# A change to a kernel

A Trainium2 kernel in Tile. Each change is traced through the code before it is run; then its result is given, and at the end why.

## The inputs

From the reference program:

~~~python
D_MODEL = 2048
BATCH = 1
SEQ = 256
DEPTH = 1
N_Q_HEADS = 16
N_KV_HEADS = 2
HEAD_DIM = 64
Q_PER_KV = N_Q_HEADS // N_KV_HEADS
WINDOW = 128
BLOCK = 128
ATTN_WIDTH = N_Q_HEADS * HEAD_DIM
KV_WIDTH = N_KV_HEADS * HEAD_DIM
SSM_GROUP = 16
SSM_GROUPS = 32
SSM_WIDTH = SSM_GROUP * SSM_GROUPS
SSM_STATE = 64
DT_MIN = 0.001
DT_MAX = 0.1
D_FF = 5632
CONV_WIDTH = 3
RMS_EPS = 1e-6
IN_COLS = ATTN_WIDTH + 2 * KV_WIDTH + SSM_WIDTH + 2 * D_MODEL
SPLIT_POINTS = (ATTN_WIDTH, ATTN_WIDTH + KV_WIDTH, ATTN_WIDTH + 2 * KV_WIDTH,
                ATTN_WIDTH + 2 * KV_WIDTH + SSM_WIDTH,
                ATTN_WIDTH + 2 * KV_WIDTH + SSM_WIDTH + D_MODEL)
NEG_BIG = -1e30
kernel_name = "hybrid_swa_s5_convffn_block"
~~~

The reference program's inputs, by name, type and shape:

~~~text
x: float32 [1, 256, 2048]
attn_norm_g: float32 [1, 2048]
w_in: float32 [1, 2048, 5888]
b_in: float32 [1, 5888]
attn_sinks: float32 [1, 16]
ssm_a_re: float32 [1, 32, 64]
ssm_a_im: float32 [1, 32, 64]
ssm_log_dt: float32 [1, 32]
ssm_b_re: float32 [1, 32, 64, 16]
ssm_b_im: float32 [1, 32, 64, 16]
ssm_c_re: float32 [1, 32, 16, 64]
ssm_c_im: float32 [1, 32, 16, 64]
ssm_d: float32 [1, 512]
w_glu: float32 [1, 512, 1024]
b_glu: float32 [1, 1024]
w_branch_attn: float32 [1, 1024, 2048]
w_branch_ssm: float32 [1, 512, 2048]
w_out: float32 [1, 2048, 2048]
ffn_norm_g: float32 [1, 2048]
w_up: float32 [1, 2048, 11264]
conv_w: float32 [1, 3, 5632]
conv_b: float32 [1, 5632]
w_down: float32 [1, 5632, 2048]
final_norm_g: float32 [2048]
~~~

## The kernel

This version passes the check below.

~~~python
import math
from contextlib import ExitStack
import concourse.bass as bass
import concourse.tile as tile
from concourse import mybir
from concourse._compat import with_exitstack
F32 = mybir.dt.float32
F32R = mybir.dt.float32r
I32 = mybir.dt.int32
AF = mybir.ActivationFunctionType
ALU = mybir.AluOpType
AX = mybir.AxisListType
P = 128
T = 256
NK = 16
D_MODEL = 2048
D_FF = 5632
NFF = D_FF // P
EPS = 1e-6
NJ = 16
LOOK = 5
TAIL = 3
WARM = 12
UNIT_NS = 2621.0
SLACK = 6300.0
G_COLS = {"ag": (0, 16), "fg": (16, 16), "fin": (32, 16)}
P_COLS = {}
_o = 0
for _n, _w in (("are", 16), ("aim", 16), ("ldt", 16), ("bin", 46), ("bglu", 8), ("d", 4), ("cb", 44), ("cw", 132),
               ("sink", 16)):
    P_COLS[_n] = (_o, _w)
    _o += _w
NPAR = _o
SLOPES = [2.0 ** (-8.0 * (h + 1) / 16.0) for h in range(16)]
LOG2E = 1.4426950408889634
MAGIC = 1.5 * 2.0 ** 23
def _pieces(v, n, bits):
    out = []
    for _ in range(n - 1):
        e = math.floor(math.log2(abs(v)))
        q = 2.0 ** (e - bits + 1)
        p = math.floor(v / q) * q
        out.append(p)
        v -= p
    out.append(v)
    return out
TWO_PI = _pieces(2.0 * math.pi, 5, 9)
LN2 = _pieces(math.log(2.0), 2, 14)
def _blocks():
    out = [("q0", NK, 4), ("kv", NK, 2), ("u", NK, 4), ("q1", NK, 4)]
    out += [(f"ga{c}", NK, 4) for c in range(4)]
    out += [(f"gs{c}", NK, 4) for c in range(4)]
    out += [(f"A{c}", 8, 4) for c in range(3)]
    out += [("glu0", 4, 4), ("glu1", 4, 4), ("A3", 8, 4)]
    out += [(f"S{c}", 4, 4) for c in range(4)]
    out += [(f"o{c}", NK, 4) for c in range(4)]
    out += [(f"up{c}", NK, 4) for c in range(22)]
    out += [(f"dn{c}", NFF, 4) for c in range(4)]
    return out
class Tally:
    ns = 0.0
def _free(ap):
    n = 1
    for d in ap.shape[1:]:
        n *= d
    return n
def dve_ns(name, a, k):
    o = k["out"] if "out" in k else a[0]
    n = _free(a[1]) if name == "tensor_reduce" else _free(o)
    rate = {"reciprocal": 6.3, "tensor_scalar": 0.53, "tensor_copy": 0.53, "memset": 0.3}.get(name, 1.042)
    return 70.0 + rate * n + (70.0 if n < 300 else 0.0)
def pe_ns(name, a, k):
    n = _free(a[0])
    return 2.5 + n * 0.4167 * (4 if name == "matmul" and a[1].dtype == F32 else 1)
class Counted:
    def __init__(self, engine, tally, cost):
        self._e, self._t, self._c = engine, tally, cost
    def __getattr__(self, name):
        fn = getattr(self._e, name)
        def call(*a, **k):
            self._t.ns += self._c(name, a, k)
            return fn(*a, **k)
        return call
@with_exitstack
def hybrid_block_kernel(
    ctx: ExitStack,
    tc: tile.TileContext,
    xT: bass.AP,
    xn: bass.AP,
    wst: bass.AP,
    gpar: bass.AP,
    par: bass.AP,
    cst: bass.AP,
    ssmb: bass.AP,
    ssmc: bass.AP,
    out: bass.AP,
):
    nc = tc.nc
    load_v, load_pe = Tally(), Tally()
    V, S, PE = Counted(nc.vector, load_v, dve_ns), nc.scalar, Counted(nc.tensor, load_pe, pe_ns)
    base = ctx.enter_context(tc.tile_pool(name="base", bufs=1))
    strm = ctx.enter_context(tc.tile_pool(name="strm", bufs=1))
    accp = ctx.enter_context(tc.tile_pool(name="accp", bufs=2, space=bass.MemoryType.PSUM))
    axp = ctx.enter_context(tc.tile_pool(name="axp", bufs=1, space=bass.MemoryType.PSUM))
    ctx.enter_context(tc.manual_schedule())
    def open_pool(name):
        cm = tc.tile_pool(name=name, bufs=1)
        return cm, cm.__enter__()
    def close_pool(cm):
        cm.__exit__(None, None, None)
    gp = base.tile([P, 48], F32, tag="gp", name="gp")
    pr = base.tile([P, NPAR], F32, tag="pr", name="pr")
    eps = base.tile([P, 1], F32, tag="eps", name="eps")
    ones = base.tile([P, P], F32, tag="ones", name="ones")
    ident = base.tile([P, P], F32, tag="ident", name="ident")
    rs = base.tile([P, T], F32, tag="rs", name="rs1")
    hb = base.tile([P, 40], F32, tag="hb", name="hb")
    Ah = base.tile([P, NK, T], F32R, tag="Ah", name="xgh")
    Al = base.tile([P, NK, T], F32R, tag="Al", name="xgl")
    mid_cm, mid = open_pool("mid")
    X = mid.tile([P, NK, T], F32, tag="tS", name="x_in")
    ath = mid.tile([P, 8, T], F32R, tag="ath", name="ath")
    atl = mid.tile([P, 8, T], F32R, tag="atl", name="atl")
    p1_cm, p1 = open_pool("p1")
    cs = p1.tile([P, 384], F32, tag="cs", name="cs")
    bT = p1.tile([P, 4, 2, P], F32, tag="bT", name="bT")
    cT = p1.tile([P, 2, NJ, 32], F32, tag="cT", name="cT")
    uY = p1.tile([P, 4, T], F32, tag="uY", name="uY")
    kvT = p1.tile([P, 2, T], F32, tag="kvT", name="kvT")
    vtok = p1.tile([P, 2, P], F32, tag="vtok", name="vtok")
    dist = cs
    def G(name, i):
        o = G_COLS[name][0]
        return gp[:, o + i : o + i + 1]
    def pcol(name, i=0, n=1):
        o = P_COLS[name][0]
        return pr[:, o + i : o + i + n]
    blocks = _blocks()
    units = []
    for name, K, m in blocks:
        kw = 1024 // (m * P)
        for k0 in range(0, K, kw):
            units.append((name, K, m, k0, kw))
    NU = len(units)
    raws = {}
    def load(u, parts=1):
        if u >= NU:
            return
        raws[u] = strm.tile([P, 1024], F32, tag="raw", name=f"raw{u}", bufs=4)
        n = 1024 // parts
        for i in range(parts):
            nc.sync.dma_start(raws[u][:, i * n : (i + 1) * n], wst[u, :, i * n : (i + 1) * n])
    prepped = {}
    def prep(i, parts=1):
        if i >= NU:
            return
        raw = raws.pop(i)
        hi = strm.tile([P, 1024], F32R, tag="whi", name=f"whi{i}", bufs=LOOK)
        lo = strm.tile([P, 1024], F32R, tag="wlo", name=f"wlo{i}", bufs=LOOK)
        n = 1024 // parts
        for j in range(parts):
            sl = slice(j * n, (j + 1) * n)
            S.copy(hi[:, sl], raw[:, sl])
            V.tensor_tensor(lo[:, sl], raw[:, sl], hi[:, sl].bitcast(F32), op=ALU.subtract)
        prepped[i] = (hi, lo)
        load(i + 4)
    def split(dh, dl, src):
        S.copy(dh, src)
        V.tensor_tensor(dl, src, dh.bitcast(F32), op=ALU.subtract)
    def bc(ap, n):
        return ap.unsqueeze(1).to_broadcast([P, n, ap.shape[-1]])
    def xg(k, gname):
        S.activation(Ah[:, k], X[:, k], AF.Identity, scale=G(gname, k))
        V.scalar_tensor_tensor(out=Al[:, k], in0=X[:, k], scalar=G(gname, k), in1=Ah[:, k].bitcast(F32),
                               op0=ALU.mult, op1=ALU.subtract)
    def rstd(ss, nm, v, y):
        S.activation(v, ss, AF.Identity, bias=eps, scale=1.0 / D_MODEL)
        S.activation(y, v, AF.Sqrt)
        V.reciprocal(y, y)
        V.tensor_tensor(nm, y, y, op=ALU.mult)
        V.scalar_tensor_tensor(out=nm, in0=nm, scalar=-0.5, in1=v, op0=ALU.mult, op1=ALU.mult)
        V.scalar_tensor_tensor(out=y, in0=nm, scalar=1.5, in1=y, op0=ALU.add, op1=ALU.mult)
    def fold(sq):
        V.tensor_tensor(sq[:, 0:2], sq[:, 0:2], sq[:, 2:4], op=ALU.add)
        V.tensor_tensor(sq[:, 0], sq[:, 0], sq[:, 1], op=ALU.add)
    V.memset(ones, 1.0)
    V.memset(eps, EPS)
    S.activation(hb[:, 0:1], eps, AF.Identity)
    nc.sync.dma_start(gp, gpar)
    nc.sync.dma_start(pr[:, 0:48], par[:, 0:48])
    nc.sync.dma_start(X[:, 0:1], xT[:, 0:1])
    load(0, 2)
    nc.sync.dma_start(X[:, 1:4], xT[:, 1:4])
    load(1)
    nc.sync.dma_start(X[:, 4:8], xT[:, 4:8])
    load(2)
    nc.sync.dma_start(X[:, 8:12], xT[:, 8:12])
    load(3)
    nc.sync.dma_start(X[:, 12:16], xT[:, 12:16])
    nc.sync.dma_start(pr[:, 48:], par[:, 48:])
    warm = axp.tile([P, P], F32, tag="at", name="warm", bufs=2)
    for i in range(WARM):
        PE.matmul(warm, ones, ones, start=True, stop=True)
    st = {}
    bq8 = base.tile([P, 8], F32, tag="bq8", name="bq8")
    def ev_u(acc):
        V.tensor_tensor(uY, acc, bc(rs, 4), op=ALU.mult)
        for i in range(4):
            S.activation(uY[:, i], uY[:, i], AF.Identity, bias=pcol("bin", i))
    def ev_kv(acc):
        V.tensor_tensor(kvT, acc, bc(rs, 2), op=ALU.mult)
        for i in range(2):
            S.activation(kvT[:, i], kvT[:, i], AF.Identity, bias=pcol("bin", 4 + i))
    def ev_q(b, acc):
        if b == 0:
            st["qT"] = p1.tile([P, 8, T], F32, tag="qT", name="qT")
        qT = st["qT"]
        d = qT[:, 4 * b : 4 * b + 4]
        V.scalar_tensor_tensor(out=d, in0=acc, scalar=0.125, in1=bc(rs, 4), op0=ALU.mult, op1=ALU.mult)
        for i in range(4 * b, 4 * b + 4):
            S.activation(qT[:, i], qT[:, i], AF.Identity, bias=bq8[:, i : i + 1])
    def ev_gate(dst, b, off, acc):
        d = dst[:, 4 * b : 4 * b + 4]
        V.tensor_tensor(d, acc, bc(rs, 4), op=ALU.mult)
        for i in range(4 * b, 4 * b + 4):
            S.activation(dst[:, i], dst[:, i], AF.Tanh, bias=hb[:, off + i : off + i + 1], scale=0.5)
    def g_norm1():
        s8 = p1.tile([P, 2, 4], F32, tag="s8", name="s8")
        ss = p1.tile([P, 2], F32, tag="ss1", name="ss1")
        v = p1.tile([P, 2], F32, tag="sv1", name="sv1")
        y = p1.tile([P, 2], F32, tag="sy1", name="sy1")
        t2 = p1.tile([P, 2], F32, tag="st1", name="st1")
        dg = p1.tile([P, 2, P], F32, tag="ot", name="dg")
        for h in range(2):
            for q in range(4):
                xq = st["xt"][:, h, 512 * q : 512 * q + 512]
                S.activation(xq, xq, AF.Square, accum_out=s8[:, h, q : q + 1])
            yield 1
        V.tensor_tensor(s8[:, :, 0:2], s8[:, :, 0:2], s8[:, :, 2:4], op=ALU.add)
        V.tensor_tensor(ss, s8[:, :, 0], s8[:, :, 1], op=ALU.add)
        yield 1
        rstd(ss, t2, v, y)
        V.tensor_scalar(hb[:, 0:32], pcol("bin", 14, 32), 0.5, None, op0=ALU.mult)
        V.tensor_scalar(hb[:, 32:40], pcol("bglu", 0, 8), 0.5, None, op0=ALU.mult)
        V.tensor_scalar(bq8, pcol("bin", 6, 8), 0.125, None, op0=ALU.mult)
        yield 1
        for h in range(2):
            S.activation(dg[:, h], ident, AF.Identity, scale=y[:, h : h + 1])
        yield 2
        ps = axp.tile([P, 2, P], F32, tag="at", name="rsb", bufs=2)
        for h in range(2):
            PE.matmul(ps[:, h], ones, dg[:, h], start=True, stop=True)
        yield 1
        S.copy(rs, ps.rearrange("p h t -> p (h t)"))
    def g_ssm():
        sp = p1.tile([P, 22, NJ], F32, tag="sp", name="sp")
        ki = p1.tile([P, NJ], I32, tag="ki", name="ki")
        E128 = p1.tile([P, 3, NJ], F32, tag="E128", name="E128")
        def t(i):
            return sp[:, i]
        def tt(o, a, b, op):
            V.tensor_tensor(o, a, b, op=op)
        def ts(o, a, s1, op0, s2=None, op1=None):
            if s2 is None:
                V.tensor_scalar(o, a, s1, None, op0=op0)
            else:
                V.tensor_scalar(o, a, s1, s2, op0=op0, op1=op1)
        def stt(o, a, s, b, op0, op1):
            V.scalar_tensor_tensor(out=o, in0=a, scalar=s, in1=b, op0=op0, op1=op1)
        def expo(dst, src, w0):
            xc, kf, r, q = t(w0), t(w0 + 1), t(w0 + 2), t(w0 + 3)
            yield ts(xc, src, -87.0, ALU.max, 88.0, ALU.min)
            yield ts(kf, xc, LOG2E, ALU.mult, MAGIC, ALU.add)
            yield ts(kf, kf, MAGIC, ALU.subtract)
            yield stt(r, kf, -LN2[0], xc, ALU.mult, ALU.add)
            yield stt(r, kf, -LN2[1], r, ALU.mult, ALU.add)
            yield ts(q, r, 1.0 / 5040.0, ALU.mult)
            for c in (1.0 / 720.0, 1.0 / 120.0, 1.0 / 24.0, 1.0 / 6.0, 0.5, 1.0):
                yield stt(q, q, c, r, ALU.add, ALU.mult)
            yield ts(ki, kf, 127.0, ALU.add, 2.0 ** 23, ALU.mult)
            yield stt(dst, q, 1.0, ki.bitcast(F32), ALU.add, ALU.mult)
        def angle():
            yield tt(th, aim, dt, ALU.mult)
            yield ts(n, th, 1.0 / (2.0 * math.pi), ALU.mult, MAGIC, ALU.add)
            yield ts(n, n, MAGIC, ALU.subtract)
            yield stt(r, n, -TWO_PI[0], th, ALU.mult, ALU.add)
            for pc in TWO_PI[1:]:
                yield stt(r, n, -pc, r, ALU.mult, ALU.add)
            yield ts(r, r, -3.1415925, ALU.max, 3.1415925, ALU.min)
        def recip_den():
            yield tt(t1, are, are, ALU.mult)
            yield tt(t2, aim, aim, ALU.mult)
            yield tt(t1, t1, t2, ALU.add)
            yield V.reciprocal(den, t1)
        def together(a, b, group):
            k = 0
            live = [a, b]
            while live:
                for c in list(live):
                    try:
                        next(c)
                    except StopIteration:
                        live.remove(c)
                k += 1
                if k % group == 0:
                    yield 1
        are, aim, ldt = pcol("are", 0, NJ), pcol("aim", 0, NJ), pcol("ldt", 0, NJ)
        dt, mag, th, n, r, sn, cn, sh, abr, abi, zr, zi, t1, t2, t3, t4, den, ar = [t(i) for i in range(18)]
        yield from together(expo(dt, ldt, 18), recip_den(), 5)
        tt(ar, are, dt, ALU.mult)
        yield from together(angle(), expo(mag, ar, 18), 5)
        S.activation(sn, r, AF.Sin)
        S.activation(sh, r, AF.Sin, scale=0.5)
        yield 1
        tt(abi, mag, sn, ALU.mult)
        tt(cn, sh, sh, ALU.mult)
        ts(cn, cn, -2.0, ALU.mult, 1.0, ALU.add)
        tt(t3, abi, are, ALU.mult)
        tt(abr, mag, cn, ALU.mult)
        tt(t2, abi, aim, ALU.mult)
        ts(abr, abr, 1.0, ALU.subtract)
        tt(t4, abr, aim, ALU.mult)
        tt(t1, abr, are, ALU.mult)
        tt(t3, t3, t4, ALU.subtract)
        tt(t1, t1, t2, ALU.add)
        tt(zi, t3, den, ALU.mult)
        tt(zr, t1, den, ALU.mult)
        yield 1
        E = base.tile([P, 2, NJ, P], F32, tag="X", name="E")
        V.memset(E[:, 0, :, 0:1], 1.0)
        V.memset(E[:, 1, :, 0:1], 0.0)
        V.tensor_copy(E[:, 0, :, 1:2], cn.unsqueeze(2))
        V.tensor_copy(E[:, 1, :, 1:2], sn.unsqueeze(2))
        L = 1
        while L < P:
            cnt = L if L < 64 else 63
            jn = min(NJ, 256 // L) if L < 64 else 2
            for j0 in range(0, NJ, jn):
                js = slice(j0, j0 + jn)
                a = p1.tile([P, 2, jn, cnt], F32, tag="T1", name=f"ea{L}_{j0}", bufs=2)
                b = p1.tile([P, 2, jn, cnt], F32, tag="T2", name=f"eb{L}_{j0}", bufs=2)
                lr = E[:, 0:1, js, L : L + 1].to_broadcast([P, 2, jn, cnt])
                li = E[:, 1:2, js, L : L + 1].to_broadcast([P, 2, jn, cnt])
                src = E[:, :, js, 1 : cnt + 1]
                if L == 64:
                    for j in range(jn):
                        S.activation(a[:, :, j], src[:, :, j], AF.Identity, scale=E[:, 0, j0 + j, L : L + 1])
                        S.activation(b[:, :, j], src[:, :, j], AF.Identity, scale=E[:, 1, j0 + j, L : L + 1])
                    yield 1
                else:
                    tt(a, src, lr, ALU.mult)
                    tt(b, src, li, ALU.mult)
                tt(E[:, 0, js, L + 1 : L + 1 + cnt], a[:, 0], b[:, 1], ALU.subtract)
                tt(E[:, 1, js, L + 1 : L + 1 + cnt], a[:, 1], b[:, 0], ALU.add)
                if L >= 8:
                    yield 1
            L *= 2
        er, ei = E[:, 0, :, 64], E[:, 1, :, 64]
        tt(t1, er, er, ALU.mult)
        tt(t2, ei, ei, ALU.mult)
        tt(E128[:, 0], t1, t2, ALU.subtract)
        tt(t1, er, ei, ALU.mult)
        ts(E128[:, 1], t1, 2.0, ALU.mult)
        ts(E128[:, 2], t1, -2.0, ALU.mult)
        yield 1
        while "consts" not in st:
            yield 1
        def z3(a):
            return a.unsqueeze(2).to_broadcast([P, NJ, 32])
        wa = p1.tile([P, NJ, 32], F32, tag="T1", name="cwa", bufs=2)
        wb = p1.tile([P, NJ, 32], F32, tag="T2", name="cwb", bufs=2)
        tt(wa, cT[:, 0], z3(zi), ALU.mult)
        tt(wb, cT[:, 1], z3(zi), ALU.mult)
        tt(cT[:, 0], cT[:, 0], z3(zr), ALU.mult)
        tt(cT[:, 1], cT[:, 1], z3(zr), ALU.mult)
        tt(cT[:, 0], cT[:, 0], wb, ALU.subtract)
        stt(cT[:, 1], cT[:, 1], -1.0, wa, ALU.mult, ALU.subtract)
        yield 1
        def bE(ri, j):
            return E[:, ri, j].unsqueeze(1).unsqueeze(1).to_broadcast([P, 2, 2, P])
        def pq_mm(j):
            c, i = j // 4, j % 4
            rows = slice(32 * i, 32 * i + 32)
            pq = axp.tile([P, 2, 2, P], F32, tag="pq", name=f"pq{j}")
            for ri in range(2):
                PE.matmul(pq[:, ri], bT[rows, c, ri], uY[rows, c], start=True, stop=True,
                          tile_position=(32 * i, 0))
            return pq
        while "u" not in st:
            yield 1
        pq = pq_mm(0)
        yield 1
        yps = {}
        def y_mm(j, x):
            c, i = j // 4, j % 4
            if i == 0:
                yps[c] = axp.tile([P, T], F32, tag="yp", name=f"yp{c}")
            o = yps[c][32 * i : 32 * i + 32]
            PE.matmul(o, cT[:, 0, j], x[:, 0], start=True, stop=False, tile_position=(0, 32 * i))
            PE.matmul(o, cT[:, 1, j], x[:, 1], start=False, stop=True, tile_position=(0, 32 * i))
        def y_ev(c):
            stt(uY[:, c], uY[:, c], pcol("d", c), yps[c], ALU.mult, ALU.add)
        x = None
        for j in range(NJ):
            a = p1.tile([P, 2, 2, P], F32, tag="T1", name=f"va{j}", bufs=2)
            b = p1.tile([P, 2, 2, P], F32, tag="T2", name=f"vb{j}", bufs=2)
            tt(a, pq, bE(0, j), ALU.mult)
            tt(b, pq, bE(1, j), ALU.mult)
            tt(a[:, 0], a[:, 0], b[:, 1], ALU.add)
            tt(a[:, 1], a[:, 1], b[:, 0], ALU.subtract)
            yield 1
            if j:
                y_mm(j - 1, x)
            Z = p1.tile([P, 2, 2, P], F32, tag="Z", name=f"z{j}", bufs=2)
            ini = p1.tile([P, 4], F32, tag="ini", name=f"ini{j}", bufs=2)
            mb = mag[:, j : j + 1].to_broadcast([P, P])
            for ri in range(2):
                V.tensor_tensor_scan(Z[:, ri, 0], mb, a[:, ri, 0], 0.0, op0=ALU.mult, op1=ALU.add)
            ts(ini[:, 2:4], Z[:, :, 0, 127], E128[:, 0, j : j + 1], ALU.mult)
            stt(ini[:, 0:1], Z[:, 1, 0, 127:128], E128[:, 2, j : j + 1], ini[:, 2:3], ALU.mult, ALU.add)
            stt(ini[:, 1:2], Z[:, 0, 0, 127:128], E128[:, 1, j : j + 1], ini[:, 3:4], ALU.mult, ALU.add)
            for ri in range(2):
                V.tensor_tensor_scan(Z[:, ri, 1], mb, a[:, ri, 1], ini[:, ri : ri + 1], op0=ALU.mult, op1=ALU.add)
            yield 1
            if j + 1 < NJ:
                pq = pq_mm(j + 1)
            x = p1.tile([P, 2, 2, P], F32, tag="T1", name=f"xa{j}", bufs=2)
            b = p1.tile([P, 2, 2, P], F32, tag="T2", name=f"xb{j}", bufs=2)
            tt(x, Z, bE(0, j), ALU.mult)
            tt(b, Z, bE(1, j), ALU.mult)
            tt(x[:, 0], x[:, 0], b[:, 1], ALU.subtract)
            tt(x[:, 1], x[:, 1], b[:, 0], ALU.add)
            if j % 4 == 0 and j:
                y_ev(j // 4 - 1)
            yield 2
        yield 1
        y_mm(NJ - 1, x)
        yield 1
        y_ev(3)
        st["ssm_done"] = True
    def g_attn():
        qT = st["qT"]
        nsink = p1.tile([P, 16], F32, tag="nsink", name="nsink")
        V.tensor_scalar(nsink, pcol("sink", 0, 16), -1.0, None, op0=ALU.mult)
        vp = axp.tile([P, 2, P], F32, tag="at", name="vp", bufs=2)
        for n in range(2):
            PE.transpose(vp[:, n], kvT[:, 1, n * P : (n + 1) * P], ident)
        yield 1
        S.copy(vtok, vp)
        for i in range(8):
            Sc = p1.tile([P, 2, 3, P], F32, tag="Sc", name=f"sc{i}")
            sps = []
            for h in range(2):
                rows = slice(64 * h, 64 * h + 64)
                ps = axp.tile([P, 3, P], F32, tag="at", name=f"sp{i}_{h}", bufs=2)
                PE.matmul(ps[:, 0], qT[rows, i, 0:P], kvT[rows, 0, 0:P], start=True, stop=True,
                          tile_position=(64 * h, 0))
                PE.matmul(ps[:, 1:3], qT[rows, i, P:T], kvT[rows, 0, 0:T], start=True, stop=True,
                          tile_position=(64 * h, 0))
                sps.append(ps)
            yield 1
            n6 = p1.tile([P, 2, 3], F32, tag="n6", name=f"n6_{i}", bufs=2)
            nm = p1.tile([P, 2, 2], F32, tag="nm", name=f"nm{i}", bufs=2)
            sm = p1.tile([P, 2, 2], F32, tag="sm", name=f"sm{i}", bufs=2)
            es = p1.tile([P, 2, 2], F32, tag="es", name=f"es{i}", bufs=2)
            nsb = nsink[:, 2 * i : 2 * i + 2].unsqueeze(2).to_broadcast([P, 2, 2])
            for h in range(2):
                V.scalar_tensor_tensor(out=Sc[:, h], in0=dist.rearrange("p (s k) -> p s k", s=3),
                                       scalar=-SLOPES[i + 8 * h], in1=sps[h], op0=ALU.mult, op1=ALU.add)
            V.tensor_reduce(n6, Sc, AX.X, ALU.max, negate=True)
            V.tensor_tensor(n6[:, :, 1:2], n6[:, :, 1:2], n6[:, :, 2:3], op=ALU.min)
            V.tensor_tensor(nm, n6[:, :, 0:2], nsb, op=ALU.min)
            V.tensor_tensor(es, nm, nsb, op=ALU.subtract)
            yield 1
            for h in range(2):
                S.activation(Sc[:, h, 0], Sc[:, h, 0], AF.Exp, bias=nm[:, h, 0:1], accum_out=sm[:, h, 0:1])
                S.activation(Sc[:, h, 1:3], Sc[:, h, 1:3], AF.Exp, bias=nm[:, h, 1:2], accum_out=sm[:, h, 1:2])
            S.activation(es, es, AF.Exp)
            yield 2
            V.tensor_tensor(sm, sm, es, op=ALU.add)
            V.reciprocal(sm, sm)
            PT = p1.tile([P, 2, 3, P], F32, tag="PT", name=f"pt{i}")
            for h in range(2):
                pp = axp.tile([P, 3, P], F32, tag="at", name=f"pp{i}_{h}", bufs=2)
                for s in range(3):
                    PE.transpose(pp[:, s], Sc[:, h, s], ident)
                S.copy(PT[:, h], pp)
            yield 1
            ov = axp.tile([P, 2, 2, 64], F32, tag="at", name=f"ov{i}", bufs=2)
            for h in range(2):
                cols = slice(64 * h, 64 * h + 64)
                PE.matmul(ov[:, 0, h], PT[:, h, 0], vtok[:, 0, cols], start=(h == 0), stop=True,
                          skip_group_check=True)
                PE.matmul(ov[:, 1, h], PT[:, h, 1], vtok[:, 0, cols], start=False, stop=False,
                          skip_group_check=True)
                PE.matmul(ov[:, 1, h], PT[:, h, 2], vtok[:, 1, cols], start=False, stop=True,
                          skip_group_check=True)
            ot = p1.tile([P, 2, 2, 64], F32, tag="ot", name=f"ot{i}")
            for n in range(2):
                for h in range(2):
                    S.activation(ot[:, n, h], ov[:, n, h], AF.Identity, scale=sm[:, h, n : n + 1])
            yield 1
            op = axp.tile([P, T], F32, tag="at", name=f"op{i}", bufs=2)
            for n in range(2):
                PE.transpose(op[:, n * P : (n + 1) * P], ot[:, n].rearrange("p h d -> p (h d)"), ident)
            yield 1
            at = p1.tile([P, T], F32, tag="at", name=f"at{i}")
            S.copy(at, op)
            split(ath[:, i], atl[:, i], at)
            yield 1
        st["attn_done"] = True
    def g_act():
        while not ("ssm_done" in st and "attn_done" in st):
            yield 1
        st["sy"] = base.tile([P, 4, 4, T], F32R, tag="X", name="sy")
        S.activation(uY, uY, AF.Gelu)
        split(st["sy"][:, 0], st["sy"][:, 1], uY)
    def g_norm2():
        sq = st["sq"]
        fold(sq)
        yield 3
        pn = axp.tile([P, 2], F32, tag="at", name="ssn2", bufs=2)
        for h in range(2):
            PE.matmul(pn[:, h : h + 1], sq[:, 0, h * P : (h + 1) * P], ones[:, 0:1], start=True, stop=True)
        yield 1
        n2 = mid.tile([P, 3, 2], F32, tag="ath", name="n2")
        dg = mid.tile([P, 2, P], F32, tag="atl", name="dg2")
        rstd(pn, n2[:, 0], n2[:, 1], n2[:, 2])
        for h in range(2):
            V.tensor_scalar(dg[:, h], ident, n2[:, 2, h : h + 1], None, op0=ALU.mult)
        yield 2
        ps = axp.tile([P, 2, P], F32, tag="at", name="rsb2", bufs=2)
        for h in range(2):
            PE.matmul(ps[:, h], ones, dg[:, h], start=True, stop=True)
        st["rs2"] = base.tile([P, T], F32, tag="rs", name="rs2")
        yield 1
        S.copy(st["rs2"], ps.rearrange("p h t -> p (h t)"))
        close_pool(st["p2cm"])
        close_pool(mid_cm)
        st["ffncm"], fp = open_pool("ffn")
        st["ffn"] = fp
        st["Hh"] = fp.tile([P, NFF, T], F32R, tag="Hh", name="Hh")
        st["Hl"] = fp.tile([P, NFF, T], F32R, tag="Hl", name="Hl")
        st["gb"] = []
        for i in range(2):
            g = fp.tile([P, 2, T + 2], F32, tag=f"gb{i}", name=f"gb{i}")
            V.memset(g[:, :, 0:2], 0.0)
            st["gb"].append(g)
    gens = []
    clock = {"dve": 0.0}
    def spawn(g, wait=0, filler=False):
        gens.append([wait, g, filler])
    def step_gens():
        for e in list(gens):
            if e[0] > 1:
                e[0] -= 1
                continue
            if e[2] and clock["dve"] + load_v.ns > load_pe.ns + SLACK:
                continue
            try:
                e[0] = next(e[1])
                while e[0] == 0:
                    e[0] = next(e[1])
            except StopIteration:
                gens.remove(e)
    def ev_A(b, acc):
        d = st["tA"][:, 4 * b : 4 * b + 4]
        V.scalar_tensor_tensor(out=d, in0=d, scalar=1.0, in1=acc, op0=ALU.add, op1=ALU.mult)
    def ev_S(b, acc):
        d, e = st["tS"][:, 4 * b : 4 * b + 4], st["tA"][:, 4 * b : 4 * b + 4]
        V.scalar_tensor_tensor(out=d, in0=d, scalar=1.0, in1=acc, op0=ALU.add, op1=ALU.mult)
        V.tensor_tensor(e, e, d, op=ALU.add)
        split(st["mh"][:, 4 * b : 4 * b + 4], st["ml"][:, 4 * b : 4 * b + 4], e)
    def ev_glu(b, acc):
        y = st["p2"].tile([P, 2, T], F32, tag="gy", name=f"gy{b}")
        g = st["p2"].tile([P, 2, T], F32, tag="gg", name=f"gg{b}")
        for i in range(2):
            S.activation(g[:, i], acc[:, 2 + i], AF.Tanh, bias=hb[:, 32 + 4 * b + 2 + i : 32 + 4 * b + 3 + i], scale=0.5)
        for i in range(2):
            S.activation(y[:, i], acc[:, i], AF.Identity, bias=hb[:, 32 + 4 * b + i : 32 + 4 * b + 1 + i], scale=0.5)
        V.scalar_tensor_tensor(out=y, in0=g, scalar=1.0, in1=y, op0=ALU.add, op1=ALU.mult)
        split(st["sy"][:, 2, 2 * b : 2 * b + 2], st["sy"][:, 3, 2 * b : 2 * b + 2], y)
    def squares(src, b):
        if b == 0:
            S.activation(st["sq"], src, AF.Square)
        else:
            s2 = st["sq2"]
            S.activation(s2, src, AF.Square)
            V.tensor_tensor(st["sq"], st["sq"], s2, op=ALU.add)
    def ev_o(b, acc):
        Xr = st["X"]
        d = Xr[:, 4 * b : 4 * b + 4]
        V.scalar_tensor_tensor(out=d, in0=acc, scalar=0.5, in1=d, op0=ALU.mult, op1=ALU.add)
        for k in range(4 * b, 4 * b + 4):
            S.activation(st["Ah"][:, k], Xr[:, k], AF.Identity, scale=G("fg", k))
            V.scalar_tensor_tensor(out=st["Al"][:, k], in0=Xr[:, k], scalar=G("fg", k),
                                   in1=st["Ah"][:, k].bitcast(F32), op0=ALU.mult, op1=ALU.subtract)
        squares(d, b)
    def ev_up(j, acc):
        rs2, fp = st["rs2"], st["ffn"]
        g = st["gb"][j % 2]
        y = fp.tile([P, 2, T], F32, tag="cy", name=f"cy{j}", bufs=2)
        v = fp.tile([P, 2, T], F32, tag="cv", name=f"cv{j}", bufs=1)
        V.tensor_tensor(g[:, :, 2 : T + 2], acc[:, 2:4], bc(rs2, 2), op=ALU.mult)
        V.tensor_tensor(v, acc[:, 0:2], bc(rs2, 2), op=ALU.mult)
        for i in range(2):
            c = 2 * j + i
            S.activation(y[:, i], g[:, i, 2 : T + 2], AF.Identity, bias=pcol("cb", c), scale=pcol("cw", 3 * c + 2))
            for tap in (1, 0):
                V.scalar_tensor_tensor(out=y[:, i], in0=g[:, i, tap : T + tap], scalar=pcol("cw", 3 * c + tap),
                                       in1=y[:, i], op0=ALU.mult, op1=ALU.add)
        S.activation(y, y, AF.Gelu)
        V.tensor_tensor(v, v, y, op=ALU.mult)
        split(st["Hh"][:, 2 * j : 2 * j + 2], st["Hl"][:, 2 * j : 2 * j + 2], v)
    def ev_dn(b, acc):
        d = st["X"][:, 4 * b : 4 * b + 4]
        V.tensor_tensor(d, d, acc, op=ALU.add)
        squares(d, b)
        for k in range(4 * b, 4 * b + 4):
            S.activation(st["xo"][:, k], st["X"][:, k], AF.Identity, scale=G("fin", k))
    ssm = g_ssm()
    st["tS"] = st["tA"] = None
    st["xt"] = mid.tile([P, 2, D_MODEL], F32, tag="tA", name="xt")
    for i in range(LOOK):
        xg(2 * i, "ag")
        if i:
            xg(2 * i + 1, "ag")
        prep(i, 4 if i == 0 else 1)
        if i == 0:
            xg(1, "ag")
        next(ssm)
        if i == 1:
            nc.sync.dma_start(ident, cst[:, 0:P])
            nc.sync.dma_start(cs, cst[:, P:512])
        if i in (2, 3):
            nc.sync.dma_start(st["xt"][:, i - 2], xn[i - 2])
    spawn(g_norm1(), 3)
    spawn(ssm, 1, True)
    spawn(g_act(), 60)
    def evac(name, acc):
        if name == "u":
            ev_u(acc)
            st["u"] = True
        elif name == "kv":
            ev_kv(acc)
            spawn(g_attn(), 2)
        elif name[0] == "q":
            ev_q(int(name[1]), acc)
        elif name[:2] == "ga":
            if st["tA"] is None:
                st["tA"] = mid.tile([P, NK, T], F32, tag="tA", name="tA")
            ev_gate(st["tA"], int(name[2]), 0, acc)
        elif name[:2] == "gs":
            if st["tS"] is None:
                st["tS"] = mid.tile([P, NK, T], F32, tag="tS", name="tS")
            ev_gate(st["tS"], int(name[2]), 16, acc)
        elif name[0] == "A":
            ev_A(int(name[1]), acc)
        elif name[0] == "S":
            ev_S(int(name[1]), acc)
        elif name[:3] == "glu":
            ev_glu(int(name[3]), acc)
        elif name[0] == "o":
            ev_o(int(name[1]), acc)
        elif name[:2] == "up":
            ev_up(int(name[2:]), acc)
        elif name[:2] == "dn":
            ev_dn(int(name[2]), acc)
    def begin(name):
        if name == "glu0":
            assert not gens
            close_pool(p1_cm)
            st["p2cm"], st["p2"] = open_pool("p2")
            p2 = st["p2"]
            st["mh"] = p2.tile([P, NK, T], F32R, tag="mh", name="mh")
            st["ml"] = p2.tile([P, NK, T], F32R, tag="ml", name="ml")
        elif name == "o0":
            st["X"] = base.tile([P, NK, T], F32, tag="X", name="xres")
            nc.gpsimd.dma_start(st["X"], xT)
            st["Ah"] = base.tile([P, NK, T], F32R, tag="Ah", name="x2h")
            st["Al"] = base.tile([P, NK, T], F32R, tag="Al", name="x2l")
            A2 = mid.tile([P, 2, 4, T], F32, tag="tA", name="sqA")
            st["sq"], st["sq2"] = A2[:, 0], A2[:, 1]
        elif name == "dn0":
            st["xo"] = base.tile([P, NK, T], F32, tag="Ah", name="xo")
            A2 = base.tile([P, 2, 4, T], F32, tag="Al", name="sqB")
            st["sq"], st["sq2"] = A2[:, 0], A2[:, 1]
    def mover(name):
        if name[0] == "A":
            return ath, atl
        if name[:3] == "glu":
            return st["sy"][:, 0], st["sy"][:, 1]
        if name[0] == "S":
            return st["sy"][:, 2], st["sy"][:, 3]
        if name[0] == "o":
            return st["mh"], st["ml"]
        if name[:2] == "up":
            return st["Ah"], st["Al"]
        if name[:2] == "dn":
            return st["Hh"], st["Hl"]
        return Ah, Al
    def g_pre():
        fold(st["sq"])
        d = base.tile([P, 1], F32, tag="dmy", name="dmy")
        S.activation(d, eps, AF.Sqrt)
        yield 1
    acc = None
    tail, deferred = [], []
    for i, (name, K, m, k0, kw) in enumerate(units):
        if k0 == 0:
            begin(name)
            assert name != "A0" or "attn_done" in st
            acc = accp.tile([P, m, T], F32, tag="acc", name=f"acc_{name}")
        mh, ml = mover(name)
        hi, lo = prepped.pop(i)
        hi = hi.rearrange("p (k m c) -> p k m c", k=kw, m=m)
        lo = lo.rearrange("p (k m c) -> p k m c", k=kw, m=m)
        if name == "dn3" and i >= NU - TAIL:
            tail.append((k0, hi, lo))
            prep(i + LOOK)
            continue
        for kk in range(kw):
            k = k0 + kk
            for c in range(m):
                o = acc[:, c]
                first = k == 0 and c % 2 == 0
                last = k == K - 1
                PE.matmul(o, hi[:, kk, c], mh[:, k], start=first, stop=False, skip_group_check=True)
                PE.matmul(o, hi[:, kk, c], ml[:, k], start=False, stop=False, skip_group_check=True)
                PE.matmul(o, lo[:, kk, c], mh[:, k], start=False, stop=last, skip_group_check=True)
        if i + LOOK < 8:
            xg(2 * (i + LOOK), "ag")
            xg(2 * (i + LOOK) + 1, "ag")
        if i == 4:
            nc.sync.dma_start(bT, ssmb)
            nc.sync.dma_start(cT, ssmc)
            st["consts"] = True
        clock["dve"] = max(clock["dve"], load_pe.ns - 2 * UNIT_NS - load_v.ns)
        step_gens()
        prep(i + LOOK)
        for d in list(deferred):
            if i >= d[0]:
                deferred.remove(d)
                evac(*d[1:])
        if k0 + kw == K:
            if name == "q0":
                deferred.append((i + 2, name, acc))
            else:
                evac(name, acc)
            if name == "o3":
                spawn(g_norm2(), 1)
            if name == "dn2":
                spawn(g_pre(), 2)
    Hh, Hl, Xr, xo, sq = st["Hh"], st["Hl"], st["X"], st["xo"], st["sq"]
    n3 = st["ffn"].tile([P, 3, 2], F32, tag="cy", name="n3", bufs=2)
    dg = st["ffn"].tile([P, 2, P], F32, tag="cv", name="dg3")
    s3 = st["sq2"]
    def half(h):
        return slice(h * P, (h + 1) * P)
    def products(h, c):
        for k0, hi, lo in tail:
            for kk in range(2):
                k = k0 + kk
                o = acc[:, c, half(h)]
                PE.matmul(o, hi[:, kk, c], Hh[:, k, half(h)], start=False, stop=False, skip_group_check=True)
                PE.matmul(o, hi[:, kk, c], Hl[:, k, half(h)], start=False, stop=False, skip_group_check=True)
                PE.matmul(o, lo[:, kk, c], Hh[:, k, half(h)], start=False, stop=k == NFF - 1, skip_group_check=True)
        d = Xr[:, 12 + c, half(h)]
        V.tensor_tensor(d, d, acc[:, c, half(h)], op=ALU.add)
        S.activation(s3[:, c, half(h)], d, AF.Square)
    def sums(h):
        ps = axp.tile([P, 1], F32, tag="at", name=f"ss3_{h}", bufs=2)
        PE.matmul(ps, sq[:, 0, half(h)], ones[:, 0:1], start=True, stop=False)
        for c in range(4):
            PE.matmul(ps, s3[:, c, half(h)], ones[:, 0:1], start=False, stop=c == 3)
        rstd(ps, n3[:, 0, h : h + 1], n3[:, 1, h : h + 1], n3[:, 2, h : h + 1])
        V.tensor_scalar(dg[:, h], ident, n3[:, 2, h : h + 1], None, op0=ALU.mult)
        for c in range(4):
            S.activation(xo[:, 12 + c, half(h)], Xr[:, 12 + c, half(h)], AF.Identity, scale=G("fin", 12 + c))
    def finish(h):
        ps = axp.tile([P, P], F32, tag="at", name=f"rsb3_{h}", bufs=2)
        PE.matmul(ps, ones, dg[:, h], start=True, stop=True)
        for c in range(0, NK, 4):
            o = xo[:, c : c + 4, half(h)]
            V.tensor_tensor(o, o, bc(ps, 4), op=ALU.mult)
            nc.sync.dma_start(out[:, c : c + 4, half(h)], o)
    order = (0, 2, 1, 3)
    for c in order:
        products(0, c)
    for n, c in enumerate(order):
        products(1, c)
        if n == 0:
            sums(0)
        if n == 2:
            finish(0)
    sums(1)
    finish(1)
    close_pool(st["ffncm"])
def _layout(inp):
    import numpy as np
    f = {k: np.asarray(v) for k, v in inp.items()}
    f = {k: (v[0] if k not in ("x", "final_norm_g") else v) for k, v in f.items()}
    w_in = f["w_in"]
    heads = np.concatenate([np.r_[i * 64 : i * 64 + 64, (i + 8) * 64 : (i + 8) * 64 + 64] for i in range(8)])
    q, kv, u = w_in[:, :1024], w_in[:, 1024:1280], w_in[:, 1280:1792]
    ga, gs = w_in[:, 1792:3840], w_in[:, 3840:5888]
    q = q[:, heads]
    glu, wa, wsm, wo = f["w_glu"], f["w_branch_attn"][heads], f["w_branch_ssm"], f["w_out"]
    up, dn = f["w_up"], f["w_down"]
    def chunks(w):
        K, n = w.shape
        kc = 1024 // n
        w = w.reshape(K // P // kc, kc, P, n)
        return w.transpose(0, 2, 1, 3).reshape(K // P // kc, P, 1024)
    def col(w, b):
        return chunks(w[:, 512 * b : 512 * b + 512])
    parts = [col(q, 0), chunks(kv), chunks(u), col(q, 1)]
    parts += [col(ga, b) for b in range(4)] + [col(gs, b) for b in range(4)]
    parts += [col(wa, b) for b in range(3)]
    for b in range(2):
        parts.append(chunks(np.concatenate([glu[:, 256 * b : 256 * b + 256], glu[:, 512 + 256 * b : 768 + 256 * b]], 1)))
    parts += [col(wa, 3)] + [col(wsm, b) for b in range(4)] + [col(wo, b) for b in range(4)]
    for j in range(22):
        parts.append(chunks(np.concatenate([up[:, 256 * j : 256 * j + 256],
                                            up[:, D_FF + 256 * j : D_FF + 256 * j + 256]], 1)))
    parts += [col(dn, b) for b in range(4)]
    wst = np.concatenate(parts, 0)
    def cols(v):
        return v.reshape(-1, P).T
    gpar = np.concatenate([cols(f["attn_norm_g"]), cols(f["ffn_norm_g"]), cols(f["final_norm_g"])], 1)
    b = f["b_in"]
    bi = np.concatenate([b[1280:1792], b[1024:1280], b[:1024][heads], b[1792:]])
    bg = cols(f["b_glu"])[:, [0, 1, 4, 5, 2, 3, 6, 7]]
    def gp(a):
        return a.reshape(NJ, 2, 64).transpose(1, 2, 0).reshape(P, NJ)
    ldt = np.repeat(f["ssm_log_dt"][:, None], 64, 1)
    order = np.array([[i, i + 8] for i in range(8)]).reshape(-1)
    par = np.concatenate([
        gp(f["ssm_a_re"]), gp(f["ssm_a_im"]), gp(ldt), cols(bi), bg, cols(f["ssm_d"]), cols(f["conv_b"]),
        f["conv_w"].reshape(3, NFF, P).transpose(2, 1, 0).reshape(P, 3 * NFF),
        np.broadcast_to(f["attn_sinks"][order], (P, 16)),
    ], 1)
    qi = np.arange(P)[:, None]
    ki = np.arange(P)[None, :]
    cur = np.where(ki <= qi, qi - ki, 1e32)
    prev = np.where(ki > qi, qi + P - ki, 1e32)
    cst = np.concatenate([np.eye(P), cur, prev, cur], 1).astype(np.float32)
    ssmb = np.zeros((4, 2, 16, 4, 2, 2, 64), np.float32)
    for ri, n in enumerate(("ssm_b_re", "ssm_b_im")):
        bb = f[n].reshape(4, 4, 2, 64, 16)
        for g2 in range(2):
            ssmb[:, g2, :, :, ri, g2, :] = bb[:, :, g2].transpose(1, 3, 0, 2)
    ssmb = ssmb.reshape(P, 4, 2, P)
    ssmc = np.zeros((2, 64, 2, NJ, 2, 16), np.float32)
    for ri, n in enumerate(("ssm_c_re", "ssm_c_im")):
        cc = f[n].reshape(NJ, 2, 16, 64)
        for g2 in range(2):
            ssmc[g2, :, ri, :, g2, :] = cc[:, g2].transpose(2, 0, 1)
    ssmc = ssmc.reshape(P, 2, NJ, 32)
    xT = f["x"][0].T.reshape(NK, P, T).transpose(1, 0, 2)
    return {"xT": xT, "xn": f["x"][0].reshape(2, P, D_MODEL), "wst": wst, "gpar": gpar, "par": par, "cst": cst, "ssmb": ssmb, "ssmc": ssmc}
def kernel(**inputs):
    import numpy as _np
    import concourse.bacc as _bacc
    import concourse.tile as _tile
    from concourse import mybir as _mybir
    from concourse.bass_utils import run_bass_kernel_spmd as _run
    nc = _bacc.Bacc("TRN2", target_bir_lowering=False, num_devices=1)
    arrays, args = {}, []
    for name, a in _layout(inputs).items():
        a = _np.ascontiguousarray(a)
        arrays[f"in_{name}_dram"] = a
        args.append(nc.dram_tensor(f"in_{name}_dram", a.shape, _mybir.dt.from_np(a.dtype), kind="ExternalInput").ap())
    args.append(nc.dram_tensor("out_0_dram", (P, NK, T), _mybir.dt.float32, kind="ExternalOutput").ap())
    with _tile.TileContext(nc) as tc:
        hybrid_block_kernel(tc, *args)
    r = _run(nc, [arrays], core_ids=[0])
    got = r.results[0]["out_0_dram"]
    return _np.ascontiguousarray(got.transpose(1, 0, 2).reshape(D_MODEL, T).T).reshape(1, T, D_MODEL)
~~~

## The check

Each version is built for the chip and then run in the instruction-level simulator with its race detector on. The run must end, and the outputs must be finite and agree with the reference within bounds. A version can fail by a data race, a semaphore race, a deadlock, NaN or inf, wrong values, a read of memory that it has not written, or a refusal by the build. The simulator fills memory that was never written with NaN and refuses most reads of bytes that still belong to an earlier tile. Tile gives a tile its slot at its first write; tiles of one tag take their slots in the order in which the code first writes them, while other ready work may be reordered; a deadlock over slots is found when the kernel is built.

## Change 1, to the kernel above

~~~diff
--- before.py
+++ after.py
@@ -22,7 +22,7 @@
 TAIL = 3
 WARM = 12
 UNIT_NS = 2621.0
-SLACK = 6300.0
+SLACK = 9000.0
 G_COLS = {"ag": (0, 16), "fg": (16, 16), "fin": (32, 16)}
 P_COLS = {}
 _o = 0
@@ -86,7 +86,6 @@
     ctx: ExitStack,
     tc: tile.TileContext,
     xT: bass.AP,
-    xn: bass.AP,
     wst: bass.AP,
     gpar: bass.AP,
     par: bass.AP,
@@ -163,7 +162,8 @@
             S.copy(hi[:, sl], raw[:, sl])
             V.tensor_tensor(lo[:, sl], raw[:, sl], hi[:, sl].bitcast(F32), op=ALU.subtract)
         prepped[i] = (hi, lo)
-        load(i + 4)
+        if i >= 4:
+            load(i + 4)
     def split(dh, dl, src):
         S.copy(dh, src)
         V.tensor_tensor(dl, src, dh.bitcast(F32), op=ALU.subtract)
@@ -187,17 +187,13 @@
     V.memset(eps, EPS)
     S.activation(hb[:, 0:1], eps, AF.Identity)
     nc.sync.dma_start(gp, gpar)
-    nc.sync.dma_start(pr[:, 0:48], par[:, 0:48])
     nc.sync.dma_start(X[:, 0:1], xT[:, 0:1])
     load(0, 2)
-    nc.sync.dma_start(X[:, 1:4], xT[:, 1:4])
-    load(1)
-    nc.sync.dma_start(X[:, 4:8], xT[:, 4:8])
-    load(2)
-    nc.sync.dma_start(X[:, 8:12], xT[:, 8:12])
-    load(3)
-    nc.sync.dma_start(X[:, 12:16], xT[:, 12:16])
-    nc.sync.dma_start(pr[:, 48:], par[:, 48:])
+    nc.sync.dma_start(X[:, 1:2], xT[:, 1:2])
+    nc.sync.dma_start(pr[:, 0:48], par[:, 0:48])
+    for i in range(1, 4):
+        nc.sync.dma_start(X[:, 2 * i : 2 * i + 2], xT[:, 2 * i : 2 * i + 2])
+        load(i)
     warm = axp.tile([P, P], F32, tag="at", name="warm", bufs=2)
     for i in range(WARM):
         PE.matmul(warm, ones, ones, start=True, stop=True)
@@ -225,19 +221,22 @@
         for i in range(4 * b, 4 * b + 4):
             S.activation(dst[:, i], dst[:, i], AF.Tanh, bias=hb[:, off + i : off + i + 1], scale=0.5)
     def g_norm1():
-        s8 = p1.tile([P, 2, 4], F32, tag="s8", name="s8")
-        ss = p1.tile([P, 2], F32, tag="ss1", name="ss1")
+        sq = mid.tile([P, 2, 4, T], F32, tag="tA", name="sq1")
         v = p1.tile([P, 2], F32, tag="sv1", name="sv1")
         y = p1.tile([P, 2], F32, tag="sy1", name="sy1")
         t2 = p1.tile([P, 2], F32, tag="st1", name="st1")
         dg = p1.tile([P, 2, P], F32, tag="ot", name="dg")
+        S.activation(sq[:, 0], X[:, 0:4], AF.Square)
+        yield 1
+        for b in range(1, 4):
+            S.activation(sq[:, 1], X[:, 4 * b : 4 * b + 4], AF.Square)
+            V.tensor_tensor(sq[:, 0], sq[:, 0], sq[:, 1], op=ALU.add)
+            yield 1
+        fold(sq[:, 0])
+        yield 2
+        ss = axp.tile([P, 2], F32, tag="at", name="ssn1", bufs=2)
         for h in range(2):
-            for q in range(4):
-                xq = st["xt"][:, h, 512 * q : 512 * q + 512]
-                S.activation(xq, xq, AF.Square, accum_out=s8[:, h, q : q + 1])
-            yield 1
-        V.tensor_tensor(s8[:, :, 0:2], s8[:, :, 0:2], s8[:, :, 2:4], op=ALU.add)
-        V.tensor_tensor(ss, s8[:, :, 0], s8[:, :, 1], op=ALU.add)
+            PE.matmul(ss[:, h : h + 1], sq[:, 0, 0, h * P : (h + 1) * P], ones[:, 0:1], start=True, stop=True)
         yield 1
         rstd(ss, t2, v, y)
         V.tensor_scalar(hb[:, 0:32], pcol("bin", 14, 32), 0.5, None, op0=ALU.mult)
@@ -620,20 +619,20 @@
             S.activation(st["xo"][:, k], st["X"][:, k], AF.Identity, scale=G("fin", k))
     ssm = g_ssm()
     st["tS"] = st["tA"] = None
-    st["xt"] = mid.tile([P, 2, D_MODEL], F32, tag="tA", name="xt")
     for i in range(LOOK):
         xg(2 * i, "ag")
         if i:
             xg(2 * i + 1, "ag")
         prep(i, 4 if i == 0 else 1)
+        if i < 4:
+            load(i + 4)
         if i == 0:
             xg(1, "ag")
         next(ssm)
-        if i == 1:
-            nc.sync.dma_start(ident, cst[:, 0:P])
-            nc.sync.dma_start(cs, cst[:, P:512])
-        if i in (2, 3):
-            nc.sync.dma_start(st["xt"][:, i - 2], xn[i - 2])
+        if i < 4:
+            nc.sync.dma_start(X[:, 2 * i + 8 : 2 * i + 10], xT[:, 2 * i + 8 : 2 * i + 10])
+    nc.sync.dma_start(pr[:, 48:], par[:, 48:])
+    nc.sync.dma_start(ident, cst[:, 0:P])
     spawn(g_norm1(), 3)
     spawn(ssm, 1, True)
     spawn(g_act(), 60)
@@ -732,6 +731,7 @@
             xg(2 * (i + LOOK), "ag")
             xg(2 * (i + LOOK) + 1, "ag")
         if i == 4:
+            nc.sync.dma_start(cs, cst[:, P:512])
             nc.sync.dma_start(bT, ssmb)
             nc.sync.dma_start(cT, ssmc)
             st["consts"] = True
@@ -858,7 +858,7 @@
             ssmc[g2, :, ri, :, g2, :] = cc[:, g2].transpose(2, 0, 1)
     ssmc = ssmc.reshape(P, 2, NJ, 32)
     xT = f["x"][0].T.reshape(NK, P, T).transpose(1, 0, 2)
-    return {"xT": xT, "xn": f["x"][0].reshape(2, P, D_MODEL), "wst": wst, "gpar": gpar, "par": par, "cst": cst, "ssmb": ssmb, "ssmc": ssmc}
+    return {"xT": xT, "wst": wst, "gpar": gpar, "par": par, "cst": cst, "ssmb": ssmb, "ssmc": ssmc}
 def kernel(**inputs):
     import numpy as _np
     import concourse.bacc as _bacc
~~~

### Trace

1. Hunks in order.
- `SLACK` 6300 → 9000: a number in the filler test of `step_gens`.
- Parameter `xn` removed from the signature.
- `prep`: `load(i + 4)` only when `i >= 4`; tag "raw", 4 slots.
- Opening DMAs: `X` in pieces 0, 1, 2:4, 4:6, 6:8; `pr[:, 0:48]` after `X[:, 1:2]`; `X[:, 8:16]` and `pr[:, 48:]` move later.
- `g_norm1`: squares of `X` into `sq1` (tag "tA", [P,2,4,T]), `fold`, then a PSUM tile `ssn1` (tag "at") from two matmuls; `s8`, `ss1` go.
- Prologue loop: `xt` gone, `load(i + 4)` for i < 4, `X` pieces from 8 up, then `pr[:, 48:]` and `ident` after the loop.
- Unit 4: the `cs` DMA is added.
- `_layout` drops `xn`.

2. Arguments. `kernel` appends an argument per entry of `_layout`: xT, wst, gpar, par, cst, ssmb, ssmc, then out. The new signature has the same order after `xT`. No line left reads `xn` or `st["xt"]`. Closed.

3. Weight slots. `load(0..3)` fill four "raw" slots. In the prologue `prep(0)` pops `raw0`, reads it, and `load(4)` follows; the same holds up to `prep(3)`/`load(7)`. `prep(4)` passes `i >= 4` and loads 8; a middle trip, `prep(20)`, loads 24; at the end `load` returns for `u >= NU`. Every unit is loaded once, after the reader of its slot's previous tile. Closed.

4. Is each `X` piece issued before its read? `xg(0)`, `xg(2)`, `xg(3)`, `xg(1)`, then 4..7 use pieces 0:8, issued in the opening. i = 4 reads `X[:, 8]` and `X[:, 9]`, issued at prologue i = 0. Unit 0 reads 10 and 11, issued at i = 1; unit 1 reads 12, 13; unit 2 reads 14, 15, issued at i = 3. Tile adds the waits on the DMAs. Closed.

5. Constants. `pcol("are")`, `"aim"`, `"ldt"` are columns 0..47, issued before `next(ssm)`. `"bin"` starts at column 48; its first reads are in `g_norm1` and the evacuations, after `pr[:, 48:]`. `ident` is issued before the units; `cs` at unit 4, before attention is spawned at the end of kv. Closed.

6. Operands of the new norm. `sq[:, 0]` is [P,4,T], so `fold` adds pairs and leaves the sum in row 0. `sq[:, 0, 0, h*P:(h+1)*P]` is a [128,128] F32 stationary operand, `ones[:, 0:1]` the moving one, output [128,1] in `ss`. Both matmuls have start=True in one bank: the Trainium skill's PSUM page says a second `first_mm` clears bits, not data, and neither column accumulates further, so column 0 keeps its value. ScalarE may read PSUM. `sq1` takes 2·4·256·4 = 8192 bytes where `xt` took 16384; tag "tA" is sized by the later 16 KiB `tA` tile, so no growth. Closed.

7. When does `rs` get its first write? It is the last line of `g_norm1`: `S.copy(rs, ps.rearrange(...))`. `spawn(g_norm1(), 3)` is not a filler, so `SLACK` does not hold it. In `step_gens`, `if e[0] > 1: e[0] -= 1; continue`: a `yield 2` skips one unit.
Trips in the old code:
- i = 0, 1: wait 3 → 2 → 1.
- i = 2, 3: squares for h = 0, 1.
- i = 4: adds.
- i = 5: `rstd`.
- i = 6: `dg`, `yield 2`.
- i = 7: skipped.
- i = 8: `rsb` matmul.
- i = 9: `S.copy(rs, ...)`.

8. The same for the new code:
- i = 0, 1: wait.
- i = 2: `Square` of `X[:, 0:4]`, `yield 1`.
- i = 3, 4, 5: b = 1, 2, 3.
- i = 6: `fold`, `yield 2`.
- i = 7: skipped.
- i = 8: `ss` matmuls, `yield 1`.
- i = 9: `rstd`, `hb`, `bq8`, `yield 1`.
- i = 10: `dg`, `yield 2`.
- i = 11: skipped.
- i = 12: `rsb` matmul, `yield 1`.
- i = 13: `S.copy(rs, ...)`.
The write comes four units later than before.

9. When is `rs` first read? q0 has K = 16, m = 4, so kw = 1024 // 512 = 2 and eight units, 0..7. At i = 7, `deferred.append((i + 2, name, acc))` sets 9. At i = 9 the order is `step_gens()`, `prep`, then `if i >= d[0]` → `evac` → `ev_q(0, acc)`, whose first instruction has `in1=bc(rs, 4)`. In the old code `step_gens` of that same unit had just issued the copy into `rs`; the margin was zero units. In the new code unit 9 has only issued `rstd`. Does anything else write `rs`? The only other writer of tag "rs" is `rs2`, in `g_norm2`, much later and under another tile. No memset touches it.

10. Could kv mend this? kv has m = 2, kw = 4, four units 8..11; `ev_kv` at i = 11 also reads `bc(rs, 2)`, again before unit 13. So both q0 and kv are evacuated with an `rs` that no earlier instruction wrote. Could Tile move the copy in front? Dependencies are tracked from the order in which accesses are traced: the read at unit 9 precedes the write at unit 13, so the copy is at most ordered after the read as a write-after-read. Besides, `manual_schedule` is open. The read therefore finds a tile that has had no first write, hence no slot or only unwritten bytes.

11. Remaining places. `bq8` is written at unit 9 in `step_gens`, before `ev_q` reads it. `assert not gens` at glu0 and `assert name != "A0" or "attn_done" in st` come far later; a larger `SLACK` only lets the filler run sooner. The `ssn1` tile comes between `warm` and `rsb` in the two "at" slots, and its readers in `rstd` precede the later tiles. Nothing found.

12. Weighing. The certain fault is the read of `rs` by `ev_q(0, acc)` at unit 9, four units before its only writer at unit 13; kv repeats it at unit 11. It holds on every schedule, since the trace order itself places the read first. NaN would follow from such a read only if it were allowed to go through, so the expected form is a read of memory never written. The forecast is failure by that read.

Verdict before the run: it reads memory that it has not written, or goes out of bounds (chance of passing: 3 in 100).

### Result

The version read memory that it had not written, or went out of bounds.

~~~text
RuntimeError: Attempt to read data for sbuf tensor rs1_74 (id: 11) accessed memory that's uninitialized
~~~

## Trying a fix

Step 9 found it: the message's `rs1_74` is the tile `rs`, named "rs1", read by `ev_q(0, acc)` at unit 9, while step 8 puts its only writer at unit 13. The repair takes four units of waiting out of `g_norm1`; deferring q0 that far would cross u's accumulator at unit 12.

~~~diff
--- before.py
+++ after.py
@@ -234,5 +234,5 @@
             yield 1
         fold(sq[:, 0])
-        yield 2
+        yield 1
         ss = axp.tile([P, 2], F32, tag="at", name="ssn1", bufs=2)
         for h in range(2):
@@ -246,5 +246,5 @@
         for h in range(2):
             S.activation(dg[:, h], ident, AF.Identity, scale=y[:, h : h + 1])
-        yield 2
+        yield 1
         ps = axp.tile([P, 2, P], F32, tag="at", name="rsb", bufs=2)
         for h in range(2):
@@ -634,5 +634,5 @@
     nc.sync.dma_start(pr[:, 48:], par[:, 48:])
     nc.sync.dma_start(ident, cst[:, 0:P])
-    spawn(g_norm1(), 3)
+    spawn(g_norm1(), 1)
     spawn(ssm, 1, True)
     spawn(g_act(), 60)
~~~

The squares now fall at units 0 to 3, `fold` at 4, `ss` at 5, `rstd` at 6, `dg` at 7, `rsb` at 8 and the copy into `rs` at 9, in `step_gens`, before q0's evacuation. All `X` pieces, `ident` and the parameters are issued before unit 0, so the earlier start needs no new data. The "at" tiles keep their order. The risk left is a fault that the first message hid, such as one in values. Chance of passing: 91 in 100.

The patched version passed the check.

The run confirms the three edits together; none was tested alone, though by the count leaving out any one puts the copy past unit 9. The patched version was not run on a chip. The patch cures the fault and keeps the new norm. It gives up the idle units before the `ss` and `rsb` matmuls and the later start of the squares. The margin is again zero units; kv at 11 is covered, and no other place needs mending.

## Why change 1 failed

The rule is Tile's: it tracks dependencies in traced order, so a later write cannot feed an earlier read. In the kernel before the change the copy fell in the same unit as the first read, still in time because `step_gens()` runs before the deferred `evac`.

By that order a chip would be harmed too: q0 and kv would be scaled by whatever bytes lay there (not run).

The trace in hindsight. Steps 7 to 9 decided it, and step 10 rightly keeps kv short as well; their counts hold. Step 4 has one false order, "`xg(0)`, `xg(2)`, `xg(3)`, `xg(1)`": `if i:` skips only the first `xg(1)`, which follows in the same trip, so the order is 0, 1, 2, 3; the finding does not depend on it. The message settles step 10's open choice, "no slot or only unwritten bytes": the bytes were uninitialized. The patched version showed no second fault. No step rested on left-out lines.

To carry over. When a change adds or removes yields in a generator stepped once per unit, count again the unit of each write that code outside the generator reads, and compare it with the unit of each such read, in an evacuation, in another generator or in the unit's own matmuls, including the order of the matmuls, `step_gens()` and `evac` within a unit.
